# A change to a kernel

A Trainium2 kernel in Tile. Each change is traced through the code before it is run; then its result is given, and at the end why.

## The inputs

From the reference program:

~~~python
D_MODEL = 1024
BATCH = 1
SEQ = 512
DEPTH = 2
GRID_W = 64
CTX_LEN = 256
CHUNK = 64
GLA_HEADS = 4
GLA_DK = 64
GLA_DV = 128
GLA_GATE_RANK = 16
GLA_GATE_TAU = 16.0
ATT_Q_HEADS = 8
ATT_KV_HEADS = 2
ATT_HEAD_DIM = 64
ATT_GROUP = ATT_Q_HEADS // ATT_KV_HEADS
ROPE_AXIS_DIM = ATT_HEAD_DIM // 2
ROPE_THETA = 10000.0
Q_BLOCK = 128
HGRN_HEADS = 8
HGRN_DF = 128
HGRN_DV = D_MODEL // HGRN_HEADS
D_FF = ((8 * D_MODEL + 3 * 256 - 1) // (3 * 256)) * 256
EVEN_SIZES = (GLA_HEADS * GLA_DK, GLA_HEADS * GLA_DK, GLA_HEADS * GLA_DV, GLA_HEADS * GLA_DV, 2 * GLA_GATE_RANK,
              ATT_Q_HEADS * ATT_HEAD_DIM, ATT_KV_HEADS * ATT_HEAD_DIM, ATT_KV_HEADS * ATT_HEAD_DIM)
ODD_SIZES = (HGRN_HEADS * HGRN_DF,) * 3 + (HGRN_HEADS * HGRN_DV,) * 2
EVEN_MIX = GLA_HEADS * GLA_DV + ATT_Q_HEADS * ATT_HEAD_DIM
ODD_MIX = HGRN_HEADS * HGRN_DV
kernel_name = 'hybrid_gla_gqa_hgrn2_prefix_dit'
_drawn_inputs = setup_inputs
def setup_inputs(seed: int = 0) -> dict:
    key = jax.random.key(seed)
    ks = iter(jax.random.split(key, 32))
    n_even, n_odd = (DEPTH + 1) // 2, DEPTH // 2
    D = D_MODEL
    def nrm(shape, scale):
        return scale * jax.random.normal(next(ks), shape, jnp.float32)
    def gain(shape):
        return 1.0 + nrm(shape, 0.02)
    return {
        'x': nrm((BATCH, SEQ, D), 1.0),
        'c': nrm((BATCH, D), 1.0),
        'ctx': nrm((BATCH, CTX_LEN, D), 1.0),
        'c_ctx': nrm((D,), 1.0),
        'mod_w': nrm((DEPTH, D, 6 * D), D ** -0.5),
        'mod_b': nrm((DEPTH, 6 * D), 0.02),
        'norm_pre_mix': gain((DEPTH, D)),
        'norm_post_mix': gain((DEPTH, D)),
        'norm_pre_ffn': gain((DEPTH, D)),
        'norm_post_ffn': gain((DEPTH, D)),
        'even_w_in': nrm((n_even, D, sum(EVEN_SIZES)), D ** -0.5),
        'gla_w_gate': nrm((n_even, 2, GLA_GATE_RANK, GLA_HEADS * GLA_DK), GLA_GATE_RANK ** -0.5),
        'gla_b_gate': nrm((n_even, 2, GLA_HEADS * GLA_DK), 0.02),
        'gla_out_norm': gain((n_even, GLA_DV)),
        'att_q_norm': gain((n_even, ATT_HEAD_DIM)),
        'att_k_norm': gain((n_even, ATT_HEAD_DIM)),
        'even_w_out': nrm((n_even, EVEN_MIX, D), EVEN_MIX ** -0.5),
        'odd_w_in': nrm((n_odd, D, sum(ODD_SIZES)), D ** -0.5),
        'hgrn_lower_bounds': nrm((2, DEPTH, HGRN_HEADS * HGRN_DF), 0.1),
        'hgrn_out_norm': gain((n_odd, HGRN_DV)),
        'odd_w_out': nrm((n_odd, ODD_MIX, D), ODD_MIX ** -0.5),
        'ffn_w_gate': nrm((DEPTH, D, D_FF), D ** -0.5),
        'ffn_w_up': nrm((DEPTH, D, D_FF), D ** -0.5),
        'ffn_w_down': nrm((DEPTH, D_FF, D), D_FF ** -0.5),
    }
def setup_inputs(seed=0):
    import zlib
    import numpy as np
    out = dict(_drawn_inputs(seed))
    spreads = {}
    factors = {'norm_post_mix': 3.838,
     'norm_pre_ffn': 3.491,
     'norm_post_ffn': 12.474,
     'gla_b_gate': 8.0,
     'gla_out_norm': 5.807,
     'att_q_norm': 8.0,
     'att_k_norm': 8.0,
     'hgrn_lower_bounds': 32.142,
     'hgrn_out_norm': 200.0}
    for name, (base, spread) in spreads.items():
        noise = np.random.default_rng([zlib.crc32(name.encode()), seed]).standard_normal(out[name].shape)
        drawn = base * np.exp(spread * noise) if base else spread * noise
        out[name] = jnp.asarray(drawn.astype(out[name].dtype))
    for name, factor in factors.items():
        out[name] = (out[name] * factor).astype(out[name].dtype)
    return out
~~~

## The kernel

This version passes the check below. Parts that the changes do not touch are left out, as marked.

~~~python
from contextlib import ExitStack
import concourse.bass as bass
import concourse.tile as tile
from concourse import mybir
from concourse._compat import with_exitstack
from concourse.masks import make_identity
F32 = mybir.dt.float32
F32R = mybir.dt.float32r
BF16 = mybir.dt.bfloat16
U8 = mybir.dt.uint8
AF = mybir.ActivationFunctionType
ALU = mybir.AluOpType
AX = mybir.AxisListType
PSUM = bass.MemoryType.PSUM
P = 128
D = 1024
KD = D // P
SEQ = 512
CTX = 256
NT = SEQ + CTX
NTT = NT // P
LT = SEQ // P
DFF = 2816
NFC = DFF // P
EPS = 1e-6
WU = 1024
AHEAD = 3
ORDER = "q kv qk0 v0 c0 prep l0 qk1 v1 g0 c1 r0 l1"
LATE = 1
TA = (1,)
# ... lines 31 to 36 stand in the diff
    def __init__(self, net, latpool):
        self.net, self.latpool, self.tiles = net, latpool, {}
    def at(self, i, k, tok):
        r = int(tok.start >= SEQ)
        if r not in self.tiles:
            pool, n = (self.net.hc, CTX) if r else (self.latpool, SEQ)
            self.tiles[r] = [
                pool.tile([P, KD, n], F32R, tag=f"h{x}{r}", bufs=1, name=f"h{x}{r}") for x in "HL"
            ]
        return self.tiles[r][i][:, k, tok.start - SEQ * r : tok.stop - SEQ * r]
    def hl(self, k, tok):
        return self.at(0, k, tok), self.at(1, k, tok)
class Net:
# ... lines 50 to 56 stand in the diff
        self.hc = pool("hc")
        self.sm = pool("sm", 4)
        self.ps = pool("ps", space=PSUM)
        self.dr = pool("dr", space=bass.MemoryType.DRAM)
    def pool(self, name, bufs=1):
        return self.tc.tile_pool(name=name, bufs=bufs, reuse_waits="tile")
    def open_pool(self, name, side="left"):
        return self.tc.alloc_tile_pool(name=name, bufs=1, side=side, reuse_waits="tile")
    def mm_tile(self, name):
# ... lines 66 to 72 stand in the diff
    def dump(self, name, ap):
        if name in self.dbg:
            self.nc.sync.dma_start(out=self.dbg[name], in_=ap)
    def constants(self):
        nc, I, cst = self.nc, self.I, self.cst
        self.ident = cst.tile([P, P], F32, name="ident")
        make_identity(nc, self.ident)
        self.neghalf = cst.tile([P, 1], F32, name="neghalf")
        nc.gpsimd.memset(self.neghalf, -0.5)
# ... lines 82 to 93 left out
        self.scT = cst.tile([P, KD, 32], F32, name="scT")
# ... lines 95 to 101 left out
    def col_rows(self, nm, r0, r1, parts):
        rows = self.wp.tile([P, WU], F32, tag="mraw", bufs=2, name=nm)[: r1 - r0, :P]
        for at, src, n in parts:
            self.nc.scalar.dma_start(out=rows[at - r0 : at - r0 + n, :], in_=src)
        pt = self.tr_tile(f"pt_{nm}")
        self.nc.tensor.transpose(pt[:, 0 : r1 - r0], rows, self.ident[0 : r1 - r0, 0 : r1 - r0])
        self.nc.vector.tensor_copy(self.col[:, r0:r1], pt[:, 0 : r1 - r0])
    def late_constants(self):
        nc, I, cst = self.nc, self.I, self.cst
# ... lines 111 to 122 left out
        mf = self.wp.tile([P, WU], F32, tag="mraw", bufs=2, name="masks_f")[:, :160].rearrange("p (m i) -> p m i", m=5)
        nc.scalar.dma_start(out=mf, in_=I["const_masks"])
        nc.vector.tensor_copy(self.masks, mf)
    def lower_bounds(self):
        nc, cst = self.nc, self.cst
        a0 = self.col[:, R_LB : R_LB + 32].rearrange("p (d l k) -> p d l k", d=2, l=2)
        tmp = self.wp.tile([P, WU], F32, tag="mraw", bufs=2, name="lb_tmp")
        mx = tmp[:, 0:16].rearrange("p (d k) -> p d k", d=2)
        nc.vector.tensor_tensor(mx, a0[:, :, 0, :], a0[:, :, 1, :], op=ALU.max)
        e = tmp[:, 16:48].rearrange("p (d l k) -> p d l k", d=2, l=2)
# ... lines 133 to 135 left out
        s = tmp[:, 48:64].rearrange("p (d k) -> p d k", d=2)
        nc.vector.tensor_tensor(s, e[:, :, 0, :], e[:, :, 1, :], op=ALU.add)
# ... lines 138 to 141 left out
        nc.vector.tensor_tensor(s, e[:, :, 0, :], e[:, :, 1, :], op=ALU.add)
        nc.vector.tensor_tensor(self.lb, s, e[:, :, 0, :], op=ALU.subtract)
        self.lb1 = cst.tile([P, 2, 8], F32, name="lb1")
        nc.vector.tensor_scalar(self.lb1, self.lb, -1.0, 1.0, op0=ALU.mult, op1=ALU.add)
# ... lines 146 to 150 left out
    def mod_loads(self, l, ms, k, pool, bufs):
        us = []
        for m in ms:
            u = (pool or self.wp).tile([P, WU], F32, tag="mraw", bufs=bufs, name=f"mraw{l}{m}{k}")
            self.nc.sync.dma_start(out=u, in_=self.I["mod_w"][l, k * P : (k + 1) * P, m * D : (m + 1) * D])
            us.append(u)
        return us
    def mod_cols(self, l, acc, n, outs):
        nc = self.nc
        rows = self.wp.tile([P, WU], F32, tag="mraw", bufs=2, name="modrows")[:, :n]
        nc.vector.tensor_copy(rows, acc)
        pt = self.tr_tile("modT")
        nb = n // P
        for b in range(nb):
            last = nc.tensor.transpose(pt[:, b * P : (b + 1) * P], rows[:, b * P : (b + 1) * P], self.ident)
        v = pt[:, :n].rearrange("p (b j s) -> p j b s", b=nb, j=4)
        for m, r, k, j, row, nj in outs:
            kk = nb * nj
            bias = self.modb[:, l * 48 + 8 * m + k : l * 48 + 8 * m + k + kk]
            dst = self.modcol[l, m][:, r, k : k + kk]
            nc.vector.tensor_tensor(
                dst.rearrange("p (j b) -> p j b", j=nj), v[:, j : j + nj, :, row], bias.rearrange("p (j b) -> p j b", j=nj), op=ALU.add
            )
        return last
    def mod_group(self, l, ms, which=None, pool=None, bufs=2):
# ... lines 176 to 178 left out
        acc = self.sc_tile("mod_acc", which)[:, :n]
        for k in range(KD):
            us = self.mod_loads(l, ms, k, pool, bufs)
            for j in range(4):
                self.nc.tensor.matmul(
                    acc[32 * j : 32 * j + 32, :],
                    self.scT[:, k, :],
                    us[j // per][:, (j % per) * n : (j % per) * n + n],
                    start=(k == 0),
                    stop=(k == KD - 1),
# ... lines 189 to 191 left out
    def mod_vec(self, pool, l, jobs):
        nc = self.nc
        ms = sorted({m for m, _ in jobs})
        accs = [pool.tile([P, D], F32, tag="macc", bufs=2, name=f"macc{l}{m}{r}") for m, r in jobs]
        for k in range(KD):
            for m, u in zip(ms, self.mod_loads(l, ms, k, None, 2)):
                for a, (mm, r) in zip(accs, jobs):
# ... lines 199 to 203 left out
                    else:
                        nc.vector.scalar_tensor_tensor(a, u, s, a, op0=ALU.mult, op1=ALU.add)
            yield
# ... lines 207 to 219 left out
    def affine(self, l, m_scale, row, streams=2):
        a = self.cst.tile([P, 2, 8], F32, name=f"aff{l}{m_scale}")
        gain = self.col[:, row + 8 * l : row + 8 * l + 8]
        self.nc.vector.scalar_tensor_tensor(
# ... lines 224 to 227 left out
            op0=ALU.add,
# ... lines 229 to 231 left out
    def gate_rows(self, l, m, row, streams=2):
# ... lines 233 to 237 left out
        pt = self.tr_tile(f"gcT{l}{m}")
        nc.tensor.transpose(pt[0:n, 0:P], gc.rearrange("p r k -> p (r k)"), self.ident)
        gt = self.wp.tile([P, WU], F32, tag="mraw", bufs=2, name=f"gt{l}{m}")[0:n, :P]
        nc.vector.tensor_copy(gt, pt[0:n, 0:P])
        self.gates[l, m] = self.dr.tile([streams, D], F32, name=f"gd{l}{m}")
        nc.scalar.dma_start(out=self.gates[l, m].rearrange("r (k p) -> (r k) p", p=P), in_=gt)
    def gate_row(self, pool, l, m, r):
        gv = pool.tile([P, D], F32, tag="gv", bufs=2, name=f"gv{l}{m}{r}")
        self.nc.scalar.dma_start(out=gv, in_=self.gates[l, m][r : r + 1, :].to_broadcast([P, D]))
        return gv
    def rstd(self, ss, n, w=1):
        nc = self.nc
        ms = self.sm.tile([P, w], F32, tag=f"ms{w}", name="ms")
        nc.vector.tensor_scalar(ms, ss, 1.0 / n, EPS, op0=ALU.mult, op1=ALU.add)
# ... lines 252 to 254 left out
    def sumsq(self, pool, src):
        junk = self.wp.tile([P, D], BF16, tag="mraw", bufs=2, name="junk")
        ss = self.sm.tile([P, 1], F32, tag="ss", name="ss")
        self.nc.scalar.activation(junk, src, AF.Square, accum_out=ss)
        return ss
    def pre_norm(self, pool, t, xt, A, B, h):
        nc = self.nc
        r = 0 if t < LT else 1
        rs = self.rstd(self.sumsq(pool, xt), D)
# ... lines 264 to 296 stand in the diff
        nc.scalar.copy(H[:, :m], raw[:, :m])
        nc.vector.tensor_tensor(L[:, :m], raw[:, :m], H[:, :m].bitcast(F32), op=ALU.subtract)
        return H[:, :m].rearrange("p (k n) -> p k n", k=k), L[:, :m].rearrange("p (k n) -> p k n", k=k)
    def unit_cols(self, w, c0, n=P):
        return self.unit(w[:, c0 : c0 + n].rearrange("(k p) m -> p k m", p=P), KD, n)
    def mm3(self, out, stat, mov, first, last):
        mm = self.nc.tensor.matmul
        mm(out, stat[0], mov[0], start=first, stop=False)
        mm(out, stat[0], mov[1], start=False, stop=False)
        mm(out, stat[1], mov[0], start=False, stop=last)
    def gemm_T(self, pt, W, h, groups, o=0):
        for t0, n in groups:
            for k in range(KD):
                self.mm3(
                    pt[:, t0 - o : t0 - o + n],
                    (W[0][:, k, :], W[1][:, k, :]),
                    h.hl(k, slice(t0, t0 + n)),
# ... lines 314 to 323 stand in the diff
        kp = KD // len(us)
        for t0 in tiles:
            pt = (psum or self.mm_tile)("nat").rearrange("p (a b) -> p a b", a=2)
            for a in range(2):
                tok = slice((t0 + a) * P, (t0 + a + 1) * P)
                for k in range(KD):
                    W = us[k // kp]
                    self.mm3(
                        pt[:, a, :n],
                        h.hl(k, tok),
                        (W[0][:, k % kp, :], W[1][:, k % kp, :]),
                        k == 0,
                        k == KD - 1,
                    )
            evac(t0, pt)
    def acc_part(self, units, act, tiles, ys, first, end=None):
        nc = self.nc
        n = len(units)
        for i, t in enumerate(tiles):
            if i % 2 == ACCP:
                pt = self.mm_tile("acc")
                pts = [pt[:, :512], pt[:, 512:]]
                outs = [(slice(0, D), pt)]
            else:
                pts = [self.sc_tile("acc", x) for x in range(2)]
                outs = [(slice(512 * x, 512 * x + 512), pts[x]) for x in range(2)]
            tok = slice(t * P, (t + 1) * P)
            for hf in range(2):
                cs = slice(hf * 512, hf * 512 + 512)
                for c in range(n):
                    self.mm3(
                        pts[hf],
                        (act[c][0][:, tok], act[c][1][:, tok]),
                        (units[c][0][:, 0, cs], units[c][1][:, 0, cs]),
# ... lines 358 to 370 stand in the diff
        nc = self.nc
        N = nt * P
        ns = nt * hpp
        kd = P // hpp
        qks = {}
        def rowp(hh):
            return slice(kd * hh, kd * hh + kd)
        def rowt(hh):
            return kd * hh if hpp > 1 else 0
        CT = pool.tile([P, ns, 32], F32, tag="CT", bufs=2, name=f"CT{nm}")
        def compact(lhs, rhs, m):
            for hh in range(hpp):
                pc = self.sc_tile(f"pc{nm}")
                pv = pc[:, : nt * 32].rearrange("p (s i) -> p s i", s=nt)
                for t in range(nt):
                    for j in range(4):
                        cs = slice(t * P + 32 * j, t * P + 32 * j + 32)
                        nc.tensor.matmul(
                            pv[32 * j : 32 * j + 32, t, :],
                            lhs[rowp(hh), cs],
                            rhs[rowp(hh), cs],
# ... lines 392 to 396 left out
                if m is None:
# ... lines 398 to 402 left out
        while b < P:
            qk = pool.tile([P, 2, N], F32, tag="qk", bufs=4, name=f"qk{nm}{b}")
            src = arr[:, 0, :]
            inap = bass.AP(
                tensor=src.tensor, offset=src.offset, ap=[src.ap[0], [N, 2], [2 * b, N // (2 * b)], [2 * N + b, 2], [1, b]]
            )
            nc.scalar.copy(qk.rearrange("p a (n h o) -> p a n h o", h=2, o=b), inap)
# ... lines 410 to 427 left out
        for hh, t0, n in groups:
# ... lines 429 to 431 left out
            for i in range(n):
                T0 = (t0 + i) * P
                for K, Q, x in ((K64, Q64, 1), (K32, Q32, 0)):
                    for j in range(2):
                        rs = slice(T0 + 64 * j, T0 + 64 * j + 64)
                        c0 = 64 * (j ^ x)
                        nc.tensor.matmul(
                            pb[64 * j : 64 * j + 64, i, c0 : c0 + 64],
                            K[:, rs],
                            Q[:, T0 + c0 : T0 + c0 + 64],
# ... lines 442 to 445 left out
            nc.scalar.copy(ST[:, hh * nt + t0 : hh * nt + t0 + n, :], pb[:, :n, :])
        for j in range(4):
            ps_ = slice(32 * j, 32 * j + 32)
# ... lines 449 to 451 left out
        for d, S0, a in ((0, Sf0, 0), (1, Sb0, 2)):
            order = list(range(nt)) if d == 0 else list(range(nt))[::-1]
            steps = order if final else order[:-1]
            order = order + [None]
            kn = pool.tile([P, len(steps), P], F32, tag="kn", bufs=1 if hpp > 1 else 2, name=f"kn{nm}{d}")
            prev = S0
            if prev is not None:
                states[d][order[0]] = prev
            pt = self.tr_tile(f"knp{nm}{d}")
# ... lines 461 to 478 left out
        for hh, t0, n in groups:
# ... lines 480 to 490 left out
    def even_mixer(self, h, mix, zu, last):
        nc, I = self.nc, self.I
# ... lines 493 to 495 left out
        gv = mix.tile([P, NTT, 512], F32, name="gvo")
        tiles = (4, 0, 2)
# ... lines 498 to 544 left out
        def values(c):
            def ev_v(t0, pt):
                nc.scalar.copy(gv[:, t0 : t0 + 2, 256 * c : 256 * c + 256], pt[:, :, :256])
            self.gemm_nat(w, 512 + 256 * c, 256, h, tiles, ev_v)
# ... lines 549 to 555 left out
        def readout(c, tiles=tiles):
            for t0 in tiles:
                cs = slice(256 * c, 256 * c + 256)
# ... lines 559 to 581 left out
        with self.pool("att") as ap:
            cat = Split(self, h.latpool)
# ... lines 584 to 589 left out
    def gla_gates(self, mixg, tp, c, zT, wg):
# ... lines 591 to 593 left out
        for t0, N in ((SEQ, CTX), (0, SEQ)):
            f = mixg.tile([P, 2, N], F32, tag=f"glaf{c}{t0}", bufs=1, name=f"glaf{c}{t0}")
            for d in range(2):
                bias = self.col[:, R_BG + 2 * d + c : R_BG + 2 * d + c + 1]
# ... lines 598 to 609 left out
    def gla_job(self, gp, c, t0, nt, f, gq, gk, gv, states):
        nc = self.nc
        N = nt * P
        tok = slice(t0 * P, t0 * P + N)
# ... lines 614 to 626 left out
    def gated_T(self, pool, src, nh, grow, cat, groups):
        nc = self.nc
        gain = self.col[:, grow : grow + 1]
        for hh in range(nh):
            for t0, n in groups:
# ... lines 632 to 634 left out
                tok = slice(t0 * P, (t0 + n) * P)
# ... lines 636 to 638 left out
    def att_prep(self, mixg, natq, natk):
        nc, I = self.nc, self.I
        tab = self.wp.tile([P, WU], F32, tag="mraw", bufs=2, name="rope")
        cs = tab[:, :256].rearrange("p (t c e) -> p t c e", t=LT, c=2)
# ... lines 643 to 649 left out
        for g in range(2):
            gv = gn[:, g, :].rearrange("p (e o) -> p e o", o=2)[:, None, :, :].to_broadcast([P, LT, 32, 2])
# ... lines 652 to 678 left out
    def attention(self, ap, natq, natk, done, filler, between):
        nc, I = self.nc, self.I
        kv, qs = {}, {}
        for r, n in ((1, CTX), (0, SEQ)):
            kv[r] = [ap.tile([P, 2, n], F32R, tag=f"k{x}{r}", name=f"k{x}{r}") for x in "HL"]
            qs[r] = ap.tile([P, 8, n], F32R, tag=f"qs{r}", name=f"qs{r}")
        half = (slice(0, 64), slice(64, P))
        def keys(g, gn):
# ... lines 687 to 690 left out
            for n in range(2):
                for to in (n, 1 - n):
                    nc.scalar.mul(kH[half[to], n, :], pk[half[n]], -0.125)
                    nc.vector.scalar_tensor_tensor(
                        kL[half[to], n, :], pk[half[n]], -0.125, kH[half[n], n, :].bitcast(F32), op0=ALU.mult, op1=ALU.subtract
                    )
        def q_of(t):
            r = int(t >= LT)
            return qs[r], slice((t - r * LT) * P, (t - r * LT + 1) * P)
        def queries(t):
            q, tok = q_of(t)
            pt = self.tr_tile("qT")
            for m in range(4):
                nc.tensor.transpose(pt[:, m * P : (m + 1) * P], natq[:, t, m * P : (m + 1) * P], self.ident)
            pv = pt.rearrange("p (m i) -> p m i", m=4)
            for n in range(2):
                H = q[half[n], 4 * n : 4 * n + 4, tok]
                nc.scalar.copy(H, pv[half[n]])
                nc.vector.tensor_tensor(q[half[1 - n], 4 * n : 4 * n + 4, tok], pv[half[n]], H.bitcast(F32), op=ALU.subtract)
        keys(LT, NTT - LT)
        for t in range(LT, NTT):
            queries(t)
        filler()
        meanwhile = {MW[0]: lambda: keys(0, LT)}
        meanwhile.update({MW[1 + t]: (lambda t=t: queries(t)) for t in range(LT)})
        def probs(hd, t):
            n = hd // 4
            q, tok = q_of(t)
            s = self.mm_tile("S")
            kn = 0
            for r in (0, 1) if t < LT else (1,):
                m = (SEQ, CTX)[r]
                for i, k in enumerate(kv[r]):
                    nc.tensor.matmul(s[:, kn : kn + m], q[:, hd, tok], k[:, n, :], start=(i == 0), stop=(i == 1))
# ... lines 725 to 727 left out
            p = ap.tile([P, NT], F32, tag="prob", bufs=4, name="prob")
            sm = self.sm.tile([P, 1], F32, tag="asm", name="asm")
            nc.scalar.activation(p[:, :kn], s[:, :kn], AF.Exp, bias=mx, scale=-1.0, accum_out=sm)
# ... lines 731 to 734 left out
        def turned(p, kn, a):
            pT = ap.tile([P, NTT, P], F32, tag="probT", bufs=4, name="probT")
            nch = kn // P
            for g in range(0, nch, 4):
                pn = min(4, nch - g)
                pt = self.tr_tile("pT")
                for i in range(pn):
                    nc.tensor.transpose(pt[:, i * P : (i + 1) * P], p[:, (g + i) * P : (g + i + 1) * P], self.ident)
                dst = pT[:, g : g + pn, :]
                src = pt[:, : pn * P].rearrange("p (c i) -> p c i", c=pn)
                if g == 0 or a in TA:
                    nc.scalar.copy(dst, src)
                else:
                    nc.vector.tensor_copy(dst, src)
            return pT
        pos = {}
        def values(j, t, pTs):
            t0, n = (0, LT) if t < LT else (LT, NTT - LT)
            kt = range(NTT) if t < LT else range(LT, NTT)
            if t == t0:
                pos[j] = self.sc_tile("attO", 0)
            po = pos[j]
            cs = slice((t - t0) * P, (t - t0 + 1) * P)
            for ci, c in enumerate(kt):
                for a in range(2):
                    vs = 128 + 64 * (j // 2)
                    nc.tensor.matmul(
                        po[64 * a : 64 * a + 64, cs],
                        natk[:, c, vs : vs + 64],
                        pTs[a][:, ci, :],
                        start=(ci == 0),
                        stop=(ci == len(kt) - 1),
                        tile_position=(0, 64 * a),
                    )
            if t == t0 + n - 1:
                tok = slice(t0 * P, (t0 + n) * P)
                done(j, po[:, : n * P], tok)
        items = [(j, t, a) for ts in (range(LT, NTT), range(LT)) for j in range(4) for t in ts for a in range(2)]
        ps, pTs, late = {}, {}, []
        for i in range(len(items) + AHEAD):
# ... lines 775 to 777 left out
            if i < len(items):
                j, t, a = items[i]
                ps[i] = probs(2 * j + a, t)
            if i >= AHEAD:
                j, t, a = items[i - AHEAD]
                pTs[a] = turned(*ps.pop(i - AHEAD), a)
                if a:
                    late.append((j, t, pTs))
# ... lines 786 to 799 stand in the diff
            def prep(hd):
                f = gp.tile([P, 2, SEQ], F32, tag="f", bufs=2, name=f"f{hd}")
                arr = gp.tile([P, 4, SEQ], F32, tag="arr", bufs=2, name=f"arr{hd}")
                ks = gp.tile([P, SEQ], F32, tag="ks", bufs=2, name=f"ks{hd}")
                S0 = []
                for d in range(2):
                    pt = self.mm_tile(f"ff{hd}{d}")
                    self.gemm_T(pt, self.unit_cols(w, (1 + d) * D + hd * P), h, ((512, 256), (0, 512)))
                    sg = gp.tile([P, NT], F32, tag="sg", bufs=2, name="sg")
                    nc.scalar.activation(sg, pt[:, :NT], AF.Sigmoid)
# ... lines 810 to 812 left out
                    nc.vector.tensor_scalar(fc[:, :CTX], sg[:, SEQ:], lb1, lb, op0=ALU.mult, op1=ALU.add)
                    nc.vector.tensor_scalar(kc, sg[:, SEQ:], nlb1, lb1, op0=ALU.mult, op1=ALU.add)
                    nc.vector.tensor_scalar(f[:, d, :], sg[:, :SEQ], lb1, lb, op0=ALU.mult, op1=ALU.add)
                    nc.vector.tensor_scalar(arr[:, 2 * d, :], sg[:, :SEQ], nlb1, lb1, op0=ALU.mult, op1=ALU.add)
# ... lines 817 to 828 left out
                    pk = self.tr_tile("kcT")
                    for i in range(2):
                        nc.tensor.transpose(pk[:, i * P : (i + 1) * P], kc[:, i * P : (i + 1) * P], self.ident)
                    kn = gp.tile([P, CTX], F32, tag="kcn", bufs=2, name="kcn")
                    nc.scalar.copy(kn, pk[:, :CTX])
                    pS = self.sc_tile("S0")
                    for i in range(2):
                        nc.tensor.matmul(
                            pS[:, :P], kn[:, i * P : (i + 1) * P], fi[:, LT + i, hd * P : (hd + 1) * P], start=(i == 0), stop=(i == 1)
                        )
                    S = gp.tile([P, P], F32, tag="S0", bufs=4, name=f"S0{hd}{d}")
                    nc.scalar.copy(S, pS[:, :P])
                    S0.append(S)
# ... lines 842 to 846 left out
                nc.vector.tensor_tensor(ks, arr[:, 0, :], arr[:, 2, :], op=ALU.add)
                nc.vector.tensor_tensor(arr[:, 1, :], q, f[:, 1, :], op=ALU.mult)
                nc.vector.tensor_tensor(arr[:, 3, :], q, f[:, 0, :], op=ALU.mult)
                return arr, q, ks, f, S0
            def head(hd, arr, q, ks, f, S0):
                def V(t, hh):
                    return fi[:, t, hd * P : (hd + 1) * P]
                def evac(hh, t0, n, po):
                    o = fi[:, 0:LT, hd * P : (hd + 1) * P]
                    nc.scalar.copy(o, po)
                    sq = gp.tile([P, LT, P], F32, tag="sq", bufs=1, name="sq")
                    nc.vector.tensor_tensor(sq, o, o, op=ALU.mult)
                    ss = self.sm.tile([P, LT], F32, tag="ss4", name="ss4")
                    nc.vector.tensor_reduce(ss, sq, axis=AX.X, op=ALU.add)
                    rs = self.rstd(ss, P, LT)
                    nc.vector.tensor_tensor(o, o, rs[:, :, None].to_broadcast([P, LT, P]), op=ALU.mult)
                self.scan(gp, f"h{hd}", arr, q, ks, 1.0, f, LT, 1, V, S0[0], S0[1], False, evac)
            def gate(c0):
                def eo(t0, pt):
                    s = self.wp.tile([P, WU], F32, tag="mraw", bufs=2, name="silu")[:, :512].rearrange("p (a n) -> p a n", a=2)
                    nc.scalar.activation(s, pt[:, :, :256], AF.Sigmoid)
                    nc.vector.tensor_tensor(s, s, pt[:, :, :256], op=ALU.mult)
                    o = fi[:, t0 : t0 + 2, c0 : c0 + 256]
                    nc.vector.tensor_tensor(o, o, s, op=ALU.mult)
                self.gemm_nat(w, 4 * D + c0, 256, h, (0, 2), eo)
            ready = prep(0)
            for hd in range(8):
                nxt = prep(hd + 1) if hd < 7 else None
                if hd == 7:
                    for c0 in (0, 256, 512):
                        gate(c0)
                head(hd, *ready)
                ready = nxt
            gate(768)
        with self.pool("ro") as rp:
# ... lines 882 to 897 stand in the diff
            pair = tiles[t0 : t0 + 2]
            pts = [self.mm_tile("oproj") for _ in pair]
            for cs in ((0, 1, 2, 3), (4, 5, 6, 7)) if t0 == 0 else (range(KD),):
                for t, pt in zip(pair, pts):
                    tok = slice(t * P, (t + 1) * P)
                    for hf in range(2):
                        n = slice(hf * 512, hf * 512 + 512)
                        for c in cs:
                            self.mm3(
                                pt[:, n],
                                cat.hl(c, tok),
                                (units[c][0][:, 0, n], units[c][1][:, 0, n]),
# ... lines 910 to 923 stand in the diff
                next(extra, None)
        def act(gH, gL, i, tok, pg, pu):
            m = tok.stop - tok.start
            s = fp.tile([P, NT], F32, tag="sil", bufs=2, name="sil")[:, :m]
            nc.scalar.activation(s, pg, AF.Silu)
            nc.vector.tensor_tensor(s, s, pu, op=ALU.mult)
            nc.scalar.copy(gH[:, i, tok], s)
            nc.vector.tensor_tensor(gL[:, i, tok], s, gH[:, i, tok].bitcast(F32), op=ALU.subtract)
        def gate_up(c0, np_):
            tiles_ = []
            for i in range(np_):
                if i % 2 == 0:
                    gH = fp.tile([P, 2, NT], F32R, tag="gH", bufs=3, name="gH")
                    gL = fp.tile([P, 2, NT], F32R, tag="gL", bufs=3, name="gL")
                tiles_.append((gH, gL, i % 2))
            rest = groups
            us = {}
            if c0 == 0:
                e0, en = early
                for i in range(np_):
                    us[i] = [self.unit_cols(x, i * P) for x in (wg, wu)]
                    pe = self.sc_tile("pearly")
                    for x in range(2):
                        self.gemm_T(pe[:, 256 * x : 256 * x + 256], us[i][x], h, (early,), e0)
                    gH, gL, ii = tiles_[i]
                    act(gH, gL, ii, slice(e0, e0 + en), pe[:, 0:256], pe[:, 256:512])
                rest = [g for g in groups if g != early] if n > 512 else ((256, 256),)
            r0, r1 = rest[0][0], rest[-1][0] + rest[-1][1]
            for i in range(np_):
                c = c0 + i
                gH, gL, ii = tiles_[i]
                u = us.get(i)
                pg = self.mm_tile("pg")
                self.gemm_T(pg, u[0] if u else self.unit_cols(wg, c * P), h, rest)
                pu = self.mm_tile("pu")
                self.gemm_T(pu, u[1] if u else self.unit_cols(wu, c * P), h, rest)
                act(gH, gL, ii, slice(r0, r1), pg[:, r0:r1], pu[:, r0:r1])
                fill(c0)
# ... lines 962 to 968 stand in the diff
            cur = gate_up(c0, np_)
            if prev is not None:
                down(*prev)
            prev = (c0, np_, cur)
            c0 += np_
        down(*prev)
    def run(self):
        nc, I, out = self.nc, self.I, self.out
        self.constants()
        x1 = self.dr.tile([NT, D], F32, name="x1")
        x2 = self.dr.tile([NT, D], F32, name="x2")
        def xin(t):
            return I["x"][0, t * P : (t + 1) * P, :] if t < LT else I["ctx"][0, (t - LT) * P : (t - LT + 1) * P, :]
        def xat(x):
            return lambda t: x[t * P : (t + 1) * P, :]
        order = (4, 5, 0, 1, 2, 3)
        lat = (0, 1, 2, 3)
        ha = self.open_pool("ha", "right")
        h = Split(self, ha)
        with self.pool("pre0") as pp:
            xT = pp.tile([P, KD, NT], F32, name="xT")
            for t in order:
                xt = pp.tile([P, D], F32, tag="xt", bufs=6, name=f"xt{t}")
                nc.sync.dma_start(out=xt, in_=xin(t))
                rs = self.rstd(self.sumsq(pp, xt), D)
                nc.vector.tensor_scalar(xt, xt, rs, None, op0=ALU.mult)
                for hf in range(2):
                    pt = self.tr_tile(f"xT{t}{hf}")
                    for kk in range(4):
                        k = hf * 4 + kk
                        nc.tensor.transpose(pt[:, kk * P : (kk + 1) * P], xt[:, k * P : (k + 1) * P], self.ident)
                    dst = xT[:, hf * 4 : hf * 4 + 4, t * P : (t + 1) * P]
                    (nc.vector.tensor_copy if hf else nc.scalar.copy)(dst, pt.rearrange("p (k i) -> p k i", k=4))
            self.mod_tiles(0, (0, 1))
            A = self.cst.tile([P, 2, 8], F32, name="aff01")
            B = self.mod_m(0, 0)
            zu = []
            for half in range(2):
                ks = slice(4 * half, 4 * half + 4)
                acc = self.sc_tile(f"mod_acc00{half}")[:, :256]
                for k in range(KD):
                    u = pp.tile([P, 2, 512], F32, tag="mraw", bufs=9, name=f"mraw00{half}{k}")
                    nc.sync.dma_start(
                        out=u,
                        in_=I["mod_w"][0, k * P : (k + 1) * P, 0:2048].rearrange("p (m f) -> p m f", m=2)[
                            :, :, 512 * half : 512 * half + 512
                        ],
                    )
                    for j in range(4):
                        nc.tensor.matmul(
# ... lines 1019 to 1022 left out
                            stop=(k == KD - 1),
                            tile_position=(0, 32 * j),
                        )
                last = self.mod_cols(0, acc, 256, [(m, r, 4 * half, 2 * m, r, 2) for m in range(2) for r in range(2)])
                gain = self.col[:, R_NPM + 4 * half : R_NPM + 4 * half + 4]
                nc.vector.scalar_tensor_tensor(
                    A[:, :, ks], self.mod_m(0, 1)[:, :, ks], 1.0, gain[:, None, :].to_broadcast([P, 2, 4]), op0=ALU.add, op1=ALU.mult
                )
                if half == 0:
                    zu += self.nat_units(I["even_w_in"][0], 1536, 288, 0)
                for r, tok in ((1, slice(512, 768)), (0, slice(0, 512))):
                    for k in range(ks.start, ks.stop):
                        x = xT[:, k, tok]
                        if r == 0 and k % 4:
                            nc.scalar.activation(x, x, AF.Identity, bias=B[:, r, k : k + 1], scale=A[:, r, k : k + 1])
                        else:
                            nc.vector.tensor_scalar(x, x, A[:, r, k : k + 1], B[:, r, k : k + 1], op0=ALU.mult, op1=ALU.add)
                        self.put(h, k, tok, x)
            zu += self.nat_units(I["even_w_in"][0], 1536, 288, 1)
            self.late_constants()
        def ender(pp, l, m, tiles, xsrc, xdst, nxt, latpool):
            if nxt is not None:
                nl, ns, nb, nrow = nxt
                h = Split(self, latpool)
            done = {}
            def gates():
                return {r: self.gate_row(pp, l, m, r) for r in ((0, 1) if len(tiles) > LT else (0,))}
            if (l, m) in self.gates:
                done["gv"] = gates()
            def end(y, t):
                if "nxt" not in done:
# ... lines 1054 to 1060 stand in the diff
        with self.pool("mix0") as mix:
            cat = self.even_mixer(h, mix, zu, last.ins)
        hb = self.open_pool("hb")
        with self.pool("wo0") as wop, self.pool("e0") as pp:
# ... lines 1065 to 1071 stand in the diff
                    self.mod_tiles(l, [m for m, r in jobs if r == 0])
                else:
                    self.mod_tiles(l, (5,))
                yield from self.mod_vec(fp, l, jobs)
                if gate:
                    self.gate_rows(l, *gate)
            mods = [
                lambda: late_mods(0, ((5, 0), (5, 1)), (5, R_NQF)),
                lambda: late_mods(1, ((0, 0), (0, 1))),
                lambda: late_mods(1, ((1, 0), (1, 1))),
# ... lines 1082 to 1098 stand in the diff
    Net(ctx, tc, I, out, dbg).run()
_INS = [
    "x", "c", "ctx", "c_ctx", "mod_w", "mod_b", "norm_pre_mix", "norm_post_mix", "norm_pre_ffn", "norm_post_ffn",
    "even_w_in", "gla_w_gate", "gla_b_gate", "gla_out_norm", "att_q_norm", "att_k_norm", "even_w_out",
    "odd_w_in", "hgrn_lower_bounds", "hgrn_out_norm", "odd_w_out", "ffn_w_gate", "ffn_w_up", "ffn_w_down",
]
def constant_arrays():
    import numpy as np
# ... lines 1107 to 1110 left out
    tok = np.arange(SEQ)
    inv = np.float32(10000.0) ** (-np.arange(0, 32, 2, dtype=np.float32) / np.float32(32))
    row, col = (tok // 64).astype(np.float32), (tok % 64).astype(np.float32)
    ang = np.concatenate([row[:, None] * inv, col[:, None] * inv], axis=-1).astype(np.float32)
    cs = np.stack([np.cos(ang), np.sin(ang)], axis=1).astype(np.float32)
    rope = np.ascontiguousarray(cs.reshape(LT, P, 2, 32).transpose(1, 0, 2, 3))
    return {"const_masks": masks, "const_rope": rope}
def kernel(**inputs):
# ... lines 1119 to 1122 left out
    src = {n: inputs[n] for n in _INS}
    src.update(constant_arrays())
    arrays, I = {}, {}
    for n, a in src.items():
        a = np.ascontiguousarray(a)
        arrays[f"in_{n}_dram"] = a
        I[n] = nc.dram_tensor(f"in_{n}_dram", a.shape, mybir.dt.from_np(a.dtype), kind="ExternalInput").ap()
    out = nc.dram_tensor("out_0_dram", (1, SEQ, D), F32, kind="ExternalOutput").ap()
# ... lines 1131 to 1134 left out
~~~

## The check

Each version is built for the chip and then run in the instruction-level simulator with its race detector on. The run must end, and the outputs must be finite and agree with the reference within bounds. A version can fail by a data race, a semaphore race, a deadlock, NaN or inf, wrong values, a read of memory that it has not written, or a refusal by the build. The simulator fills memory that was never written with NaN and refuses most reads of bytes that still belong to an earlier tile. Tile gives a tile its slot at its first write; tiles of one tag take their slots in the order in which the code first writes them, while other ready work may be reordered; a deadlock over slots is found when the kernel is built. The race detector takes semaphore waits and drains, with what follows from them, as order. Queue order serves between TensorE's matmuls and transposes, except in the row-tile case below; on another engine it does not order a compute instruction's write after an earlier compute instruction's read, whatever the distance. It also counts as data races, when nothing orders them, two engines on one PSUM bank and 32-partition quadrant, reads included; two matmuls from different row tiles of one tiling mode into one bank and quadrant; and two Pool instructions in which different Q7 cores both read or both write the same 16 partitions, the cores being counted from each operand's start partition. A wait on an engine's compute instruction covers its earlier compute instructions. Most reads of SBUF or PSUM bytes last written under another tensor's name are refused, padding included.

## Change 1, to the kernel above

~~~diff
--- before.py
+++ after.py
@@ -31,6 +31,7 @@
 RD = (18, 20, 22)
 MW = (2, 5, 8, 11, 14)
 ACCP = 1
+AFT = 1
 FILL0 = 4
 R_C, R_CC, R_NPM, R_MB, R_NQM, R_NPF, R_NQF, R_BG, R_LB, R_GG, R_HG, R_END = 0, 8, 16, 32, 128, 144, 160, 176, 180, 212, 213, 214
 class Split:
@@ -50,7 +51,8 @@
     def __init__(self, ctx, tc, I, out, dbg=None):
         self.tc, self.nc, self.I, self.out, self.dbg = tc, tc.nc, I, out, dbg or {}
         tc.nc.scalar.preload_act_table_set("silu_and_others")
-        self.turn = 0
+        self.side = 0
+        self.turns = []
         pool = lambda name, bufs=1, **k: ctx.enter_context(tc.tile_pool(name=name, bufs=bufs, **k))
         self.cst = pool("cst")
         self.wp = pool("wp")
@@ -66,7 +68,7 @@
         return self.ps.tile([P, 1024], F32, tag="mm", bufs=2, name=name)
     def sc_tile(self, name, which=None):
         if which is None:
-            self.turn = which = 1 - self.turn
+            self.side = which = 1 - self.side
         return self.ps.tile([P, 512], F32, tag=f"sc{which}", bufs=1, name=name)
     def tr_tile(self, name):
         return self.ps.tile([P, 512], F32, tag="tr", bufs=2, name=name)
@@ -264,33 +266,34 @@
         xn = pool.tile([P, D], F32, tag="xn", bufs=2, name=f"xn{t}")
         nc.vector.tensor_scalar(xn, xt, rs, None, op0=ALU.mult)
         tok = slice(t * P, (t + 1) * P)
-        for hf in range(2):
-            pt = self.tr_tile(f"hT{t}{hf}")
-            f = pool.tile([P, 4, P], F32, tag="hf", bufs=2, name=f"hf{t}{hf}")
-            for kk in range(4):
-                k = hf * 4 + kk
-                nc.tensor.transpose(pt[:, kk * P : (kk + 1) * P], xn[:, k * P : (k + 1) * P], self.ident)
-            for kk in range(4):
-                k = hf * 4 + kk
-                src = pt[:, kk * P : (kk + 1) * P]
-                nc.scalar.activation(f[:, kk, :], src, AF.Identity, bias=B[:, r, k : k + 1], scale=A[:, r, k : k + 1])
-            ks = slice(hf * 4, hf * 4 + 4)
-            self.put(h, ks, tok, f)
+        def turn():
+            for hf in range(2):
+                pt = self.tr_tile(f"hT{t}{hf}")
+                f = pool.tile([P, 4, P], F32, tag="hf", bufs=2, name=f"hf{t}{hf}")
+                for kk in range(4):
+                    k = hf * 4 + kk
+                    nc.tensor.transpose(pt[:, kk * P : (kk + 1) * P], xn[:, k * P : (k + 1) * P], self.ident)
+                for kk in range(4):
+                    k = hf * 4 + kk
+                    src = pt[:, kk * P : (kk + 1) * P]
+                    nc.scalar.activation(f[:, kk, :], src, AF.Identity, bias=B[:, r, k : k + 1], scale=A[:, r, k : k + 1])
+                ks = slice(hf * 4, hf * 4 + 4)
+                self.put(h, ks, tok, f)
+        return turn
     def put(self, h, k, tok, f):
         H, L = h.hl(k, tok)
         self.nc.scalar.copy(H, f)
         self.nc.vector.tensor_tensor(L, f, H.bitcast(F32), op=ALU.subtract)
-    def post_norm(self, pool, y, x, gv):
+    def post_norm(self, pool, y, x, gv, in_place):
         nc = self.nc
         rs = self.rstd(self.sumsq(pool, y), D)
-        tmp = pool.tile([P, D], F32, tag="xn", bufs=2, name="pn")
+        tmp = y if in_place else pool.tile([P, D], F32, tag="pn", bufs=1, name="pn")
         nc.vector.scalar_tensor_tensor(tmp, y, rs, gv, op0=ALU.mult, op1=ALU.mult)
         nc.vector.tensor_tensor(x, x, tmp, op=ALU.add)
-    def unit(self, src, k, n, pool=None):
+    def unit(self, src, k, n, pool=None, to=None):
         nc = self.nc
         raw = self.wp.tile([P, WU], F32, tag="raw", bufs=3, name="raw")
-        H = (pool or self.wp).tile([P, WU], F32R, tag="wH", bufs=4, name="wH")
-        L = (pool or self.wp).tile([P, WU], F32R, tag="wL", bufs=4, name="wL")
+        H, L = to or [(pool or self.wp).tile([P, WU], F32R, tag=f"w{x}", bufs=4, name=f"w{x}") for x in "HL"]
         m = k * n
         rv = raw[:, :m].rearrange("p (k n) -> p k n", k=k)
         nc.sync.dma_start(out=rv, in_=src)
@@ -314,10 +317,10 @@
                     k == 0,
                     k == KD - 1,
                 )
-    def nat_units(self, w, c0, n, half):
+    def nat_units(self, w, c0, n, half, to=None):
         src = w[half * 512 : half * 512 + 512, c0 : c0 + n].rearrange("(k p) m -> p k m", p=P)
         if 4 * n <= WU:
-            return [self.unit(src, 4, n)]
+            return [self.unit(src, 4, n, to=to)]
         return [self.unit(src[:, 2 * q : 2 * q + 2, :], 2, n) for q in range(2)]
     def gemm_nat(self, w, c0, n, h, tiles, evac, psum=None, us=None):
         us = us or self.nat_units(w, c0, n, 0) + self.nat_units(w, c0, n, 1)
@@ -358,13 +361,15 @@
                         c == 0,
                         c == n - 1,
                     )
+                if hf == 0:
+                    self.turn(1)
             for cs, pt in outs:
                 if first:
-                    nc.scalar.copy(ys[t][:, cs], pt)
+                    nc.scalar.copy(ys[:, t, cs], pt)
                 else:
-                    nc.vector.tensor_tensor(ys[t][:, cs], ys[t][:, cs], pt, op=ALU.add)
+                    nc.vector.tensor_tensor(ys[:, t, cs], ys[:, t, cs], pt, op=ALU.add)
             if end is not None:
-                end(ys[t], t)
+                end(ys[:, t, :], t)
     def rows_unit(self, w, c, pool=None):
         return self.unit(w[c * P : (c + 1) * P, :].rearrange("p (o n) -> p o n", o=1), 1, D, pool)
     def scan(self, pool, nm, arr, q, ksum, dscale, f, nt, hpp, V, Sf0, Sb0, final, o_evac):
@@ -786,14 +791,15 @@
                     pTs = {}
             while len(late) > (LATE if i < len(items) + AHEAD - 1 else 0):
                 values(*late.pop(0))
-    def odd_mixer(self, h, mix):
+    def odd_values(self, fi, h, c0, tiles, us=None):
+        def ev(t0, pt):
+            self.nc.scalar.copy(fi[:, t0 : t0 + 2, c0 : c0 + 256], pt[:, :, :256])
+        self.gemm_nat(self.I["odd_w_in"][0], 3 * D + c0, 256, h, tiles, ev, us=us)
+    def odd_mixer(self, h, fi):
         nc, I = self.nc, self.I
         w = I["odd_w_in"][0]
-        fi = mix.tile([P, NTT, D], F32, name="fio")
-        for c0 in range(0, D, 256):
-            def ev(t0, pt, c0=c0):
-                nc.scalar.copy(fi[:, t0 : t0 + 2, c0 : c0 + 256], pt[:, :, :256])
-            self.gemm_nat(w, 3 * D + c0, 256, h, (4, 0, 2), ev)
+        for c0 in range(256, D, 256):
+            self.odd_values(fi, h, c0, (4, 0, 2))
         with self.pool("hg") as gp:
             ones = gp.tile([P, CTX], F32, tag="ones", name="ones")
             nc.gpsimd.memset(ones, 1.0)
@@ -882,16 +888,19 @@
             cat = Split(self, h.latpool)
             self.gated_T(rp, lambda t, hh: fi[:, t, hh * P : (hh + 1) * P], 8, R_HG, cat, ((0, 4),))
         return cat
-    def post_pre(self, pp, y, t, gvs, xsrc, xdst, nxt):
+    def post_pre(self, pp, y, t, gvs, xsrc, xdst, nxt, in_place):
         nc = self.nc
         xt = pp.tile([P, D], F32, tag="xt", bufs=2, name=f"xr{t}")
         nc.sync.dma_start(out=xt, in_=xsrc(t))
-        self.post_norm(pp, y, xt, gvs[0 if t < LT else 1])
+        self.post_norm(pp, y, xt, gvs[0 if t < LT else 1], in_place)
         if xdst is not None:
             nc.sync.dma_start(out=xdst(t), in_=xt)
         if nxt is not None:
             A, B, h = nxt
-            self.pre_norm(pp, t, xt, A, B, h)
+            self.turns.append(self.pre_norm(pp, t, xt, A, B, h))
+    def turn(self, left=0):
+        while len(self.turns) > left:
+            self.turns.pop(0)()
     def out_proj(self, wop, pp, w, cat, tiles, end):
         units = [self.rows_unit(w, c) if c < 4 else self.rows_unit(w, c, wop) for c in range(KD)]
         for t0 in range(0, len(tiles), 2):
@@ -910,14 +919,16 @@
                                 c == 0,
                                 c == KD - 1,
                             )
+                    if t == pair[0] and cs[-1] == KD - 1:
+                        self.turn()
             for t, pt in zip(pair, pts):
                 end(pt, t)
-    def ffn(self, fp, yp, l, h, tiles, early, end, extra=iter(())):
+        self.turn()
+    def ffn(self, fp, ys, l, h, tiles, early, end, extra=iter(()), after=None):
         nc, I = self.nc, self.I
         wg, wu, wd = I["ffn_w_gate"][l], I["ffn_w_up"][l], I["ffn_w_down"][l]
         n = len(tiles) * P
         groups = ((0, 512), (512, 256)) if n > 512 else ((0, 512),)
-        ys = {t: yp.tile([P, D], F32, tag=f"y{t}", name=f"yf{t}") for t in tiles}
         parts = [2] * 9 + [4]
         def fill(c):
             if c >= FILL0:
@@ -962,7 +973,21 @@
             return [(gH[:, ii, :], gL[:, ii, :]) for gH, gL, ii in tiles_]
         def down(c0, np_, g):
             units = [self.rows_unit(wd, c0 + i) for i in range(np_)]
-            self.acc_part(units, g, tiles, ys, c0 == 0, end if c0 + np_ == NFC else lambda y, t: fill(c0 + 2))
+            if c0 + np_ < NFC:
+                self.acc_part(units, g, tiles, ys, c0 == 0, lambda y, t: fill(c0 + 2))
+                return
+            follow = after and after(fp)
+            def last(y, t):
+                end(y, t)
+                if follow and t == AFT:
+                    next(follow)
+            self.acc_part(units, g, tiles, ys, c0 == 0, last)
+            if follow:
+                self.turn(2)
+                next(follow)
+            self.turn()
+            for _ in follow or ():
+                pass
         c0 = 0
         prev = None
         for np_ in parts:
@@ -1054,7 +1079,7 @@
                     if "gv" not in done:
                         done["gv"] = gates()
                     done["nxt"] = nxt and (self.affine(nl, ns, nrow, 1 if ns == 4 and nl else 2), self.mod_m(nl, nb), h)
-                self.post_pre(pp, y, t, done["gv"], xsrc, xdst if xdst(t) is not None else None, done["nxt"])
+                self.post_pre(pp, y, t, done["gv"], xsrc, xdst if xdst(t) is not None else None, done["nxt"], m == 5)
             return end, nxt and h
         def only_lat(f):
             return lambda t: f(t) if t < LT else None
@@ -1065,7 +1090,9 @@
             end, h = ender(pp, 0, 2, order, xin, xat(x1), (0, 4, 3, R_NPF), hb)
             self.out_proj(wop, pp, I["even_w_out"][0], cat, order, end)
         ha.release()
-        with self.pool("y1") as yp, self.pool("f0") as fp, self.pool("e1") as pp:
+        yp = self.open_pool("y1")
+        ys = yp.tile([P, NTT, D], F32, name="y1")
+        with self.pool("f0") as fp, self.pool("e1") as pp:
             end, h1 = ender(pp, 0, 5, order, xat(x1), only_lat(xat(x2)), (1, 1, 0, R_NPM), hb)
             def late_mods(l, jobs, gate=None):
                 if l:
@@ -1082,17 +1109,25 @@
                 lambda: late_mods(1, ((2, 0), (3, 0)), (2, R_NQM, 1)),
                 lambda: late_mods(1, ((4, 0), (5, 0)), (5, R_NQF, 1)),
             ]
-            self.ffn(fp, yp, 0, h, order, (512, 256), end, (None for m in mods for _ in m()))
-        with self.pool("mix1") as mix:
-            cat = self.odd_mixer(h1, mix)
+            def values(fp):
+                to = [[fp.tile([P, 2, NT], F32R, tag=f"g{x}", bufs=3, name=f"o{x}").rearrange("p a n -> p (a n)") for x in "HL"]]
+                to.append([fp.tile([P, D], F32R, tag="macc", bufs=2, name=f"o{x}") for x in "HL"])
+                us = [u for half in range(2) for u in self.nat_units(I["odd_w_in"][0], 3 * D, 256, half, to[half])]
+                for t0 in (4, 0, 2):
+                    self.odd_values(ys, h1, 0, (t0,), us)
+                    yield
+            self.ffn(fp, ys, 0, h, order, (512, 256), end, (None for m in mods for _ in m()), values)
+        cat = self.odd_mixer(h1, ys)
+        yp.release()
         hc = self.open_pool("hc1", "right")
         with self.pool("wo1") as wop, self.pool("e2") as pp:
             end, h = ender(pp, 1, 2, lat, xat(x2), xat(x1), (1, 4, 3, R_NPF), hc)
             self.out_proj(wop, pp, I["odd_w_out"][0], cat, lat, end)
         hb.release()
         with self.pool("y3") as yp, self.pool("f1") as fp, self.pool("e3") as pp:
+            ys = yp.tile([P, LT, D], F32, name="y3")
             end, _ = ender(pp, 1, 5, lat, xat(x1), lambda t: out[0, t * P : (t + 1) * P, :], None, None)
-            self.ffn(fp, yp, 1, h, lat, (0, 256), end)
+            self.ffn(fp, ys, 1, h, lat, (0, 256), end)
         hc.release()
 @with_exitstack
 def tile_hybrid_backbone(ctx: ExitStack, tc: tile.TileContext, I, out, dbg=None):
~~~

### Trace

1. Hunks in order.
- `AFT = 1` is new.
- The PSUM toggle `self.turn` becomes `self.side`, and a list `self.turns` appears. `sc_tile` follows.
- `pre_norm` returns a closure `turn` holding the transposes (tag `tr`), tag `hf` and `put`.
- `post_norm` gains `in_place`; its temporary is `y` or a new tag `pn` (bufs=1).
- `unit` and `nat_units` accept ready tiles `to`.
- `acc_part` calls `self.turn(1)` after `hf == 0`, and `ys` becomes one tile indexed `[:, t, ...]`.
- `odd_values` is split out, and `odd_mixer` starts at column 256 on a tile passed in.
- `post_pre` queues closures, and `turn(left)` drains them.
- `out_proj` drains inside each pair and at its end.
- `ffn` takes `ys` and `after`, with a special last `down`.
- `run` opens pool `y1` by hand, adds `values`, and releases the pool after `odd_mixer`.

2. Name clash: does the method `turn` collide with the old integer? `__init__` now sets only `side` and `turns`, and `sc_tile` reads `self.side`, so `self.turn` resolves to the method. The toggle sequence is unchanged. The closure inside `pre_norm` is a local name.

3. Is the queue drained before h1 is read? Layer 0's last part has order 4,5,0,1,2,3.
- i=0: empty, then `end` gives [4].
- i=1: `turn(1)` pops nothing, then [4,5].
- i=2: 4 is popped, then [5,0].
- i=3 (t=1): 5 is popped, then [0,1]. Next comes `next(follow)` with t0=4, which reads h1 tokens 512 to 767, written by the closures of 4 and 5.
- i=4: 0 is popped, then [1,2].
- i=5: 1 is popped, then [2,3].
- `turn(2)` pops nothing, and `next(follow)` with t0=0 reads tokens 0 to 255, already put.
- `self.turn()` puts 2 and 3, and the `for _ in follow or ()` loop does t0=2.
Every block is written in program order before its read, so Tile sees each dependence.

4. Tag `xn`, bufs=2, now lives until the closure runs. At most two are pending in the sequence above: each third allocation comes after a pop. In `out_proj`, `end` queues 4 and 5. The next pair's first tile, with `cs[-1] == 7`, drains both before `end(0)` needs a slot. For the first pair the queue is empty. Had `pn` still used `xn`, two pending tiles would have blocked it; it has its own tag. There is no slot cycle. `hf` is allocated and consumed inside the closure.

5. PSUM while a closure runs: in `out_proj` both `mm` slots may be held by `pts`. The closure uses only `tr`, which nothing there holds. In `acc_part` the half-finished sum sits in `mm` or `sc`, and the transposes clear bits only in their own bank. The zero region, as the Trainium skill's PSUM page states, is one 2 KiB bank, so the sums survive. At i=3 the part uses an `mm` tile, evacuated before `end`, and `odd_values` then takes an `mm` slot. Nothing waits on a later instruction.

6. In-place `post_norm`: `sumsq` reads `y` on ScalarE, `rs` depends on `ss`, and `scalar_tensor_tensor(tmp, y, rs, gv)` writes `y` over itself with an identical pattern on VectorE, fp32 in SBUF. The flag is `m == 5`, so only the SBUF `ys` is affected. With m == 2, `y` is PSUM and `pn` is used. Overlap of source and destination is exact, element for element, and `scalar_tensor_tensor` has two tensor sources, so no second port runs ahead on one of them.

7. Can `ys[:, 4:6, 0:256]` be overwritten while still needed? `end(4)` and `end(5)` read those rows earlier in code, and the final add into `x` precedes them in code. Rows 0,1 are overwritten after `end(1)`, and rows 2,3 after `end(3)`. The later parts of `acc_part` touch only their own t. These WAR edges are on one tile and tracked.

8. The operand tiles `to`. Half 0 takes tags `gH`, `gL` (bufs=3). Parts 0 to 8 make tiles 0 to 8, and the last part makes 9 and 10. The new one is the twelfth and reuses the slot of tile 8, whose `down(*prev)` came before. The shape is [P,2,768], viewed as 1536; `unit` writes 1024 and `gemm` reads only `H[:, :m]`, m=1024, so no unwritten bytes are read.
Half 1 takes two `macc` slots of 4 KiB. Are the mod accumulators finished? Each fill is guarded by `c >= FILL0`: the gate side gives 7·2+4 = 18, the down side c0=2..16 gives 8·6 = 48, total 66. Five jobs of eight yields make 40, so all are exhausted and `macc` is free. The 512-row halves match `kp = 8 // 2 = 4`.

9. Would `wH` and `wL` (bufs=4) deadlock? The last `down` holds four units of four. `values` gives both halves `to`, and passes `us`, so `gemm_nat` requests no `wH`. Only `raw` rotates. This closes by `H, L = to or [...]`, a two-element list.
F32R destinations are written by `scalar.copy` and `tensor_tensor`, as the ordinary `wH` and `wL` are.

10. Slot of h1: tags `hH0`, `hL0` in `hb` and `hH1`, `hL1` in `hc`, bufs=1, shared with the FFN's `h`. All reads of `h` are in `gate_up`, before the last `down`. The first h1 write comes after them in code. `cat` of `odd_mixer` is first written after `gate(768)`, the last h1 read.

11. Coverage of `fi`: columns 0:256 for tiles 4,5,0,1,2,3 come from `values`, and columns 256:1024 from the loop over (4, 0, 2). All are written before `prep` reads `fi[:, LT + i, ...]`. The tile is the same tensor, so no foreign name is involved.

12. Pool order: `hb` left, `y1` left, then f0 and e1 close; `hg` and `ro` close; `yp.release()`; later `hb.release()`. That is stack order. Right side: `ha` is gone before `hc1`.
Space in KiB: f0 phase is hb 32, hc 16, wp 52, y1 24, f0 50, e1 28 = 202, unchanged from before since `pn` is never taken there. The e0 phase is 32+32+16+52+32+32 = 196 with `pn`, under the 202 that already fits beside the same constants. The e2 phase also sums to 196.

13. Layer 1: `after=None` makes `follow` None, so `last` calls only `end`, and `follow or ()` is empty. `nxt` is None, so nothing is queued. `ys` of [P,4,D] is indexed with t 0..3.

14. Weighing: the riskiest new access is the read of h1 tokens 512 to 767 inside the last `down`, closed by `self.turn(1)` at i=3 popping tile 5. Next is the reuse of `gH` and `macc`, closed by the counts in step 8. No failing line was found. What remains is unseen left-out lines and a builder check on pools. The forecast is a pass.

Verdict before the run: it passes the check (chance of passing: 88 in 100).

### Result

The version passed the check.

## Why change 1 passed

A near version read memory that it had not written, or went out of bounds:

~~~text
RuntimeError: Attempt to read data for sbuf tensor hH0_9634 (id: 1055) accessed memory that's potentially conflicting with
  - hH0_5300 (line 45, id: 639)
~~~

From that version to this one:

~~~diff
--- before.py
+++ after.py
@@ -983,8 +983,8 @@
                     next(follow)
             self.acc_part(units, g, tiles, ys, c0 == 0, last)
-            for left in (1, 0):
-                if follow:
-                    next(follow, None)
-                self.turn(left)
+            if follow:
+                self.turn(2)
+                next(follow)
+            self.turn()
             for _ in follow or ():
                 pass
~~~

The exposed place is the end of the last `down` of layer 0. `odd_values` reads h1 by `h.hl(k, tok)`, but h1 is now written only when a queued closure runs `put`. Tile draws a read-after-write edge only from a write that the code issues earlier.

With order 4, 5, 0, 1, 2, 3, `self.turn(1)` in `acc_part` puts tiles 4, 5, 0 and 1, and `[2, 3]` is pending when `acc_part` returns. The passing code calls `self.turn(2)` (pops nothing), then `next(follow)` for t0=0, which reads tiles 0 and 1. Then `self.turn()` puts 2 and 3, and only then does `for _ in follow or ()` issue t0=2.

The near version looped over `(1, 0)`, drawing `next(follow, None)` before `self.turn(left)`. Its first trip issued t0=0 and then put only tile 2; its second issued t0=2, reading tile 3's columns before their `put`. The message fits: `hH0_9634`, likely h1's high half, was read where the bytes still belonged to `hH0_5300`, likely the FFN's `h` in the same bufs=1 slot. The message does not name the columns. The deciding rule is the check's: most reads of bytes last written under another tensor's name are refused.

On a chip. No chip run of this version is shown, and a pass in the simulator leaves that open.

The trace in hindsight. The forecast was right. Step 3 decided it: it ran the queue from `[4]` to `[2, 3]`, saw that `turn(2)` pops nothing, and placed `self.turn()` before the t0=2 read, the order that the near version lacked. No step that the verdict rests on is false, but an aside in step 4 is: it says that, had `pn` still used `xn`, two pending tiles would have blocked it, yet by the sequences in steps 3 and 4 every `post_norm` call meets at most one pending tile. Recounts agree: 18 + 48 = 66 fills against 5 × 8 = 40 yields, the twelfth `gH` on tile 8's slot, and 202 and 196 KiB. Step 14 ranked the tile 5 pop as riskiest, while by the replay of the near version the place that broke is the read of tile 3; the message names `hH0`, which rules out tiles 4 and 5. Step 8's yield count rests partly on left-out lines of `mod_vec`, and step 12's sums leave out the constants; the pass settles both doubts, and the doubt about pool release order.

To carry over. When writes are deferred into a queue of closures, replay the queue with real tile numbers up to each reader, the last drain included, and check that every tile the reader spans has been popped before the read is issued.
